# A change to a kernel

A Trainium2 kernel in raw Bass. Each change is traced through the code before it is run; then its result is given, and at the end why.

## The inputs

From the reference program:

~~~python
D_MODEL = 1024
BATCH = 1
SEQ = 256
DEPTH = 2
DEC_BATCH = 1
DEC_SEQ = 64
PAST_LEN = 128
CHUNK = 64
WINDOW = 128
HEAD_DIM = 64
SWA_HEADS = 8
SWA_KV_HEADS = 2
FOX_HEADS = 8
D_FF = 2816
CONV_W = 3
ROPE_THETA = 10000.0
Q_BLOCK = 128
LN_EPS = 1e-5
NEG = -1e30
ALPHA = (2.0 * DEPTH) ** 0.25
BETA = (8.0 * DEPTH) ** -0.25
SWA_Q = SWA_HEADS * HEAD_DIM
SWA_KV = SWA_KV_HEADS * HEAD_DIM
FOX_W = FOX_HEADS * HEAD_DIM
SIZES = [SWA_Q, SWA_KV, SWA_KV, FOX_W, FOX_W, FOX_W, FOX_HEADS, D_MODEL, D_MODEL]
SPLIT_AT = [int(v) for v in np.cumsum(SIZES)[:-1]]
D_IN = int(sum(SIZES))
V_COLS = [(SWA_Q + SWA_KV, SWA_Q + 2 * SWA_KV), (SWA_Q + 2 * SWA_KV + 2 * FOX_W, SWA_Q + 2 * SWA_KV + 3 * FOX_W)]
SCALE = HEAD_DIM ** -0.5
kernel_name = 'hybrid_swa_sink_fox_convffn_stream_step'
_drawn_inputs = setup_inputs
def setup_inputs(seed: int = 0) -> dict:
    key = jax.random.key(seed)
    ks = jax.random.split(key, 32)
    f32 = jnp.float32
    nrm = lambda k, shape, s: jax.random.normal(k, shape, f32) * s
    swa_rows = min(WINDOW, PAST_LEN)
    col_scale = jnp.ones((D_IN,), f32)
    for lo, hi in V_COLS:
        col_scale = col_scale.at[lo:hi].set(BETA)
    return {
        'x_prompt': nrm(ks[0], (BATCH, SEQ, D_MODEL), 1.0),
        'x_sample': nrm(ks[1], (DEC_BATCH, DEC_SEQ, D_MODEL), 1.0),
        'cache_swa_k': nrm(ks[2], (DEPTH, DEC_BATCH, swa_rows, SWA_KV_HEADS, HEAD_DIM), 1.0),
        'cache_swa_v': nrm(ks[3], (DEPTH, DEC_BATCH, swa_rows, SWA_KV_HEADS, HEAD_DIM), 1.0),
        'cache_fox_k': nrm(ks[4], (DEPTH, DEC_BATCH, PAST_LEN, FOX_HEADS, HEAD_DIM), 1.0),
        'cache_fox_v': nrm(ks[5], (DEPTH, DEC_BATCH, PAST_LEN, FOX_HEADS, HEAD_DIM), 1.0),
        'cache_fox_logf': jax.nn.log_sigmoid(1.0 + nrm(ks[6], (DEPTH, DEC_BATCH, PAST_LEN, FOX_HEADS), 1.0)),
        'state_conv': nrm(ks[7], (DEPTH, DEC_BATCH, CONV_W - 1, D_FF), 1.0),
        'w_in': nrm(ks[8], (DEPTH, D_MODEL, D_IN), D_MODEL ** -0.5) * col_scale,
        'b_f': 1.0 + nrm(ks[9], (DEPTH, FOX_HEADS), 0.1),
        'attn_sink': nrm(ks[10], (DEPTH, SWA_HEADS), 0.1),
        'w_pa': nrm(ks[11], (DEPTH, SWA_Q, D_MODEL), SWA_Q ** -0.5),
        'w_pb': nrm(ks[12], (DEPTH, FOX_W, D_MODEL), FOX_W ** -0.5),
        'w_o': nrm(ks[13], (DEPTH, D_MODEL, D_MODEL), D_MODEL ** -0.5) * BETA,
        'ln1_g': 1.0 + nrm(ks[14], (DEPTH, D_MODEL), 0.02),
        'ln1_b': nrm(ks[15], (DEPTH, D_MODEL), 0.02),
        'w_gate': nrm(ks[16], (DEPTH, D_MODEL, D_FF), D_MODEL ** -0.5),
        'w_up': nrm(ks[17], (DEPTH, D_MODEL, D_FF), D_MODEL ** -0.5) * BETA,
        'conv_w': nrm(ks[18], (DEPTH, CONV_W, D_FF), CONV_W ** -0.5),
        'conv_b': nrm(ks[19], (DEPTH, D_FF), 0.01),
        'w_down': nrm(ks[20], (DEPTH, D_FF, D_MODEL), D_FF ** -0.5) * BETA,
        'ln2_g': 1.0 + nrm(ks[21], (DEPTH, D_MODEL), 0.02),
        'ln2_b': nrm(ks[22], (DEPTH, D_MODEL), 0.02),
    }
def setup_inputs(seed=0):
    import zlib
    import numpy as np
    out = dict(_drawn_inputs(seed))
    spreads = {}
    factors = {'cache_fox_k': 4.098,
     'cache_fox_v': 2.743,
     'cache_fox_logf': 8.0,
     'state_conv': 3.173,
     'attn_sink': 64.0,
     'conv_b': 35.562}
    for name, (base, spread) in spreads.items():
        noise = np.random.default_rng([zlib.crc32(name.encode()), seed]).standard_normal(out[name].shape)
        drawn = base * np.exp(spread * noise) if base else spread * noise
        out[name] = __import__('jax').numpy.asarray(drawn.astype(out[name].dtype))
    for name, factor in factors.items():
        out[name] = (out[name] * factor).astype(out[name].dtype)
    return out
~~~

## The kernel

This version passes the check below. Parts that the changes do not touch are left out, as marked.

~~~python
from contextlib import ExitStack
import numpy as np
import concourse.bass as bass
from concourse import mybir
P = 128
F32, F32R, BF16 = mybir.dt.float32, mybir.dt.float32r, mybir.dt.bfloat16
ALU = mybir.AluOpType
ACT = mybir.ActivationFunctionType
AX = mybir.AxisListType
DM, TP, TS, DEPTH, PAST = 1024, 256, 64, 2, 128
HD, DFF, CONV = 64, 2816, 3
CHUNK = 64
# ... lines 13 to 15 left out
PART = (256 + 64) // 4
NEG = -1e30
THETA = 10000.0
TOK = TP + TS
KC = DM // P
FT = DFF // P
KEYS = TOK + PAST
KV = 10
NH = 8
PAIRS = 8
# ... lines 26 to 36 left out
SLOTS = 4
# ... lines 38 to 67 left out
for _u in UNITS:
    if _u is None:
        continue
    if _u[0] == "pab":
        TILES += [("pa", _u[1]), ("pb", _u[1])]
# ... lines 73 to 79 stand in the diff
    kind, i = tile
    return AT[("pab", i)] if kind in ("pa", "pb") else AT[("down", i, 2)] if kind == "down" else AT[tile]
SCHEDULE = {}
def at_unit(u, *step):
    SCHEDULE.setdefault(u, []).append(step)
KEY_TILES = [0, 2, 3, 4, 5]
TOP = -1
at_unit(TOP, "cache", 0)
at_unit(TOP, "cache", 1)
at_unit(TOP, "params", 0)
at_unit(3, "forget", 0)
at_unit(6, "logf", 0)
# ... lines 92 to 103 stand in the diff
    at_unit(_a, "soften", _p)
    at_unit(_a + 2, "turn", _p)
    at_unit(_a + 3, "values", _p)
for _k in range(2):
    at_unit(10 + 3 * _k, "sums", _k)
at_unit(AT[("pab", 2)], "root", 0)
at_unit(AT[("down", 0, 2)], "root", 1)
at_unit(AT[("wo", 1)], "shift", 0)
# ... lines 112 to 120 left out
for _u in range(TOP, NU):
    for _s, _i in SCHEDULE.get(_u, []):
# ... lines 123 to 128 left out
        USES += [(k, _i) for k in {"logf": (), "rope": (), "sums": (), "root": (), "soften": (), "scores": ("s2", "s0", "s1"), "turn": ("t0", "t1", "t2"),
# ... lines 130 to 132 left out
while len(USES) % 4:
    USES.append(None)
USE = {u: n for n, u in enumerate(USES) if u}
# ... lines 136 to 141 stand in the diff
    f = np.zeros((P, CF_ALL), np.float32)
    f[:, CF_ID:CF_ID + P] = np.eye(P)
# ... lines 144 to 146 left out
    pos = np.concatenate([np.arange(TP), PAST + np.arange(TS)]).astype(np.float32)
# ... lines 148 to 154 left out
    back = 2 * CHUNK
# ... lines 156 to 162 left out
def build(nc, A, O):
    (y_prompt, y_sample, p_swa_k, p_swa_v, p_fox_k, p_fox_v, p_logf, p_conv,
     s_swa_k, s_swa_v, s_fox_k, s_fox_v, s_logf, s_conv) = O
    with ExitStack() as ctx:
        def sb(name, shape, dt=F32):
            return ctx.enter_context(nc.sbuf_tensor(name, shape, dt))
        def sem(name):
            return ctx.enter_context(nc.semaphore(name))
# ... lines 171 to 185 left out
        kT = within("kT", 3 * PAIRS * TOK, [P, 5, KEYS])
        kv = within("kv", 3 * PAIRS * TOK + 5 * KEYS, [P, 3, KV * P])
# ... lines 188 to 205 left out
        logf = sb("logf", [NH, TOK])
# ... lines 207 to 211 left out
        logf_t = sb("logf_t", [P, 3, NH])
        stage = sb("stage", [P, 2, TP + P])
# ... lines 214 to 220 left out
        rden = sb("rden", [P, PAIRS, 5])
        EXT = TOK + 4
# ... lines 223 to 228 stand in the diff
        swapped = probs[:, 1, :].rearrange("p (k t) -> p k t", t=TOK)
        vectors = probs[:].rearrange("p a b -> p (a b)").rearrange("p (k t) -> p k t", t=TOK)
# ... lines 231 to 241 left out
        g_halves = conv[:].rearrange("p a b -> p (a b)")[:, 0:DM // 2]
        b_halves = a_ext[:].rearrange("p a b -> p (a b)")[:, 0:DM // 2]
# ... lines 244 to 246 left out
        id32 = cf[:, CF_ID:CF_ID + P]
        mean_w = cf[:, CF_MEAN:CF_MEAN + P]
# ... lines 249 to 254 stand in the diff
        tables_in, forget_in = sem("tables_in"), sem("forget_in")
        matrices_in = sem("matrices_in")
# ... lines 257 to 262 left out
        copied = sem("copied")
        a_gated, b_gated = sem("a_gated"), sem("b_gated")
        spare_done = sem("spare_done")
        cache_turned, logf_turned = sem("cache_turned"), sem("logf_turned")
# ... lines 267 to 270 left out
        z_ready, log_ready, logf_ready, f_ready = sem("z_ready"), sem("log_ready"), sem("logf_ready"), sem("f_ready")
        roped = sem("roped")
        kv_turned, keys_turned = sem("kv_turned"), sem("keys_turned")
# ... lines 274 to 288 left out
        tail_copied, tails_turned = sem("tail_copied"), sem("tails_turned")
# ... lines 290 to 294 left out
        rows_free = sem("rows_free")
        kv_stored, logf_stored, conv_stored, stored = (sem("kv_stored"), sem("logf_stored"), sem("conv_stored"),
# ... lines 297 to 299 left out
        gate_pass = sem("gate_pass")
        def n(l, k, per):
            return l * per + k
        def unit_n(l, u):
# ... lines 304 to 318 stand in the diff
                    "o": (o_split, n(l, i + 1, PAIRS) + 1), "shift": (shift_ready, n(l, i + 1, 2)),
                    "mean": (mean_copied, n(l, i + 1, 2)), "part": (mean_squared, n(l, i + 1, 2)),
                    "square": (var_ready, n(l, i + 1, 2))}[kind]
        def tile_released(l, tile):
            kind, i = tile
# ... lines 324 to 329 stand in the diff
        landed_at = []
        for u in range(NU):
# ... lines 332 to 335 left out
        COLUMNS = slice(P, P + 3)
        Y_PARTS = [(0, 0), (1, 0), (2, 0), (2, 1), (0, 1), (1, 1)]
        Y_BANKS = [bank[6], bank[7], bank[0], bank[1], bank[2], bank[3]]
        Y_SAMPLE, Y_PROMPT = [2, 3], [0, 1, 4, 5]
        def y_half(k):
            half = Y_PARTS[k][1]
            return slice(half * DM // 2, (half + 1) * DM // 2)
        def y_place(k):
            return y_rows[:, Y_PARTS[k][0], y_half(k)]
# ... lines 345 to 352 stand in the diff
            kind, _, c = UNITS[u]
            return (DOWN_CHUNKS[c][1] - DOWN_CHUNKS[c][0] if kind == "down" else KC) * P
        def small_inputs(queue, l):
            def load(dst, src):
                queue.dma_start(dst, src).then_inc(inputs_in[l], 16)
# ... lines 358 to 370 left out
        def _(sp):
            def columns(w, l, c0, width=P):
                return w[l].rearrange("(c p) e -> p c e", p=P)[:, :, c0:c0 + width]
            def x_quarter(q):
                cols = slice(q * DM // 4, (q + 1) * DM // 4)
                sp.dma_start(xin[:, 0:2, cols],
                             A["x_prompt"][0].rearrange("(t p) d -> p t d", p=P)[:, :, cols]).then_inc(x_in[q], 16)
                sp.dma_start(xin[0:TS, 2, cols], A["x_sample"][0][:, cols]).then_inc(x_in[q], 16)
            sp.dma_start(id32, A["const_f"][:, CF_ID:CF_ID + P]).then_inc(matrices_in, 16)
            x_quarter(0)
            x_quarter(1)
            for half in range(2):
                part = slice(half * KC // 2, (half + 1) * KC // 2)
                sp.dma_start(raw[:, 0, :].rearrange("p (c e) -> p c e", e=P)[:, part, :],
                             columns(A["w_in"], 0, C_KA)[:, part, :]).then_inc(first_in[half], 16)
# ... lines 386 to 391 stand in the diff
            for l in range(DEPTH):
                for u in range(NU):
                    if u == AHEAD and l > 0:
                        sp.wait_ge(o_split, n(l, 1, PAIRS))
                        sp.sem_inc(gate_pass, 1)
# ... lines 397 to 402 stand in the diff
                    slot = u % SLOTS
                    sp.wait_ge(lo_made, unit_n(l, u + 1))
                    sp.sem_inc(gate_pass, 1)
                    flat = raw[:, slot, :]
                    dst = flat.rearrange("p (c e) -> p c e", e=P)
                    if kind == "qa":
                        for g in range(2):
                            sp.dma_start(dst[:, :, g * HD:(g + 1) * HD],
                                         columns(A["w_in"], l, C_QA + (i + 4 * g) * HD, HD)).then_inc(landed[slot], 16)
                    elif kind == "pab":
# ... lines 413 to 416 left out
                        sp.dma_start(dst[:, 4:8, :], columns(A["w_pb"], l, i * P)).then_inc(landed[slot], 16)
# ... lines 418 to 421 left out
                    else:
# ... lines 423 to 426 left out
                        sp.dma_start(dst, columns(A[w], l, c0 + i * P)).then_inc(landed[slot], 16)
            for n_done, k in enumerate(Y_PROMPT):
                t = Y_PARTS[k][0]
                sp.wait_ge(y_done, n_done + 1)
                sp.dma_start(y_prompt[0, t * P:(t + 1) * P, y_half(k)], y_place(k)).then_inc(y_stored, 16)
            sp.wait_ge(y_stored, 96)
        @block.gpsimd
        def _(pool):
            def passed(wait_sem, value):
                pool.wait_ge(wait_sem, value)
                pool.sem_inc(gate_pass, 1)
# ... lines 438 to 440 left out
            for l in range(DEPTH):
                pool.dma_start(w_f[:, l, :, :], A["w_in"][l].rearrange("(c p) e -> p c e", p=P)[:, :, C_F:C_F + NH])\
# ... lines 443 to 445 left out
            nc.gpsimd.tensor_copy(cb[:], cb_wide).then_inc(masks_ready, 1)
            for l in range(DEPTH):
# ... lines 448 to 456 stand in the diff
                        pool.dma_start(dst_p[l, 0].rearrange("t h d -> t (h d)"), kv[:, 1, cols]).then_inc(kv_stored, 16)
                        pool.dma_start(dst_s[l, 0, keep:PAST].rearrange("t h d -> t (h d)"),
                                       kv[0:TS, 2, cols]).then_inc(kv_stored, 16)
                    else:
                        pool.dma_start(dst_p[l, 0].rearrange("(t p) h d -> p t (h d)", p=P),
                                       kv[:, 0:2, cols]).then_inc(kv_stored, 16)
                        pool.dma_start(dst_s[l, 0].rearrange("t h d -> t (h d)"),
                                       kv[0:TS, 2, cols]).then_inc(kv_stored, 16)
                def spread_forget(p):
                    out, at = bias[:, p % 2, :], 2 * (p - 4)
                    for hd in range(2):
                        pool.dma_start(out[:, 3 * P * hd:3 * P * (hd + 1)],
                                       f_rows[l, at + hd:at + hd + 1, 0:3 * P].to_broadcast([P, 3 * P])).then_inc(bias_in[p % 2], 16)
                        pool.dma_start(out[hd * TS:(hd + 1) * TS, 6 * P:],
                                       f_rows[l, at + hd:at + hd + 1, 3 * P:].to_broadcast([TS, TS + PAST])).then_inc(bias_in[p % 2], 16)
                def hide(p):
                    out = bias[:, p % 2, :]
                    pool.wait_ge(bias_in[p % 2], 64 * n(l, (p - 4) // 2 + 1, 2))
                    for hd in range(2):
                        part = out[:, 3 * P * hd:3 * P * (hd + 1)]
# ... lines 477 to 482 stand in the diff
                spread_forget(4)
                spread_forget(5)
                hide(4)
                hide(5)
                for p in (6, 7):
# ... lines 488 to 494 stand in the diff
                store_kv(p_swa_k, s_swa_k, 0, 1, True)
                store_kv(p_fox_k, s_fox_k, 2, 4, False)
                passed(tails_turned, n(l, 1, 1))
# ... lines 498 to 500 left out
                passed(logf_stored, 32 * n(l, 1, 1))
                passed(conv_stored, 32 * n(l, 1, 1))
                pool.sem_inc(rows_free, 1)
# ... lines 504 to 512 left out
            pool.wait_ge(kv_stored, 16 * STORES_KV * DEPTH)
            pool.wait_ge(logf_stored, 32 * DEPTH)
            pool.wait_ge(conv_stored, 32 * DEPTH)
            pool.wait_ge(stored, 32 * DEPTH)
        @block.tensor
        def _(pe):
            def claim(l, key):
                at = USE[key]
                back = at - 4
                while back >= 0 and USES[back] is None:
                    back -= 4
                if back >= 0:
                    pe.wait_ge(*released(l, USES[back]))
                elif l > 0:
                    last = len(USES) - 4 + at
                    while USES[last] is None:
                        last -= 4
                    pe.wait_ge(*released(l - 1, USES[last]))
                else:
                    for copied_by in x_copied:
                        pe.wait_ge(copied_by, KC // 2)
                return bank[4 + at % 4]
# ... lines 535 to 539 left out
            def products(out, slot, n_chunks, hi, lo, k0, begin, end, ready=None, c0=0):
                for c in range(n_chunks):
# ... lines 542 to 546 left out
                    mm = pe.matmul(out, wl, hi[:, k0 + c, :], start=False, stop=end and c == n_chunks - 1)
                return mm
            def group(l, u0, count):
# ... lines 550 to 552 left out
                for c in range(KC):
# ... lines 554 to 559 left out
                    for k, out in enumerate(outs):
                        mm = pe.matmul(out, w_hi[:, (u0 + k) % SLOTS, c, :], act_lo[:, c, :], start=False,
                                       stop=c == KC - 1)
                        if c == KC - 1:
                            mm.then_inc(unit_used, 1)
            def unit(l, u):
# ... lines 566 to 574 left out
                if kind == "pab":
                    for part, k0 in (("pa", 0), ("pb", 4)):
                        out = claim_tile(l, (part, i))
                        mm = products(out[:, 0:TOK], slot, 4, o_hi, o_lo, k0, True, True, ready, c0=k0)
                elif kind == "down":
                    k0, k1 = DOWN_CHUNKS[c]
                    out = claim_tile(l, ("down", i)) if c == 0 else bank[TILE[("down", i)] % 4]
                    mm = products(out[:, 0:TOK], slot, k1 - k0, h_hi, h_lo, k0, c == 0, c == 2, ready)
                else:
                    out = claim_tile(l, (kind, i))
                    mm = products(out[:, 0:TOK], slot, KC, act_hi, act_lo, 0, True, True, ready)
                mm.then_inc(unit_used, credit(u))
            def done(mm):
                mm.then_inc(spare_done, 1)
            def turned(out, src):
                rows, cols = src.shape
                if cols == P:
                    return pe.transpose(out, src, id32[0:rows, 0:rows])
                return pe.matmul(out, src, id32[0:rows, 0:rows], start=True, stop=True)
            def settled():
                pe.sem_inc(gate_pass, 1)
            def step(l, kind, i):
# ... lines 597 to 602 left out
                elif kind == "cache" and i == 0:
                    pe.wait_ge(inputs_in[l], 16 * LANDED_INPUTS)
                    b = claim(l, ("cache", 0))
                    for t in range(4):
                        mm = turned(b[:, t * P:(t + 1) * P], kcache[:, (t + 1) * P:(t + 2) * P])
                    done(mm)
                elif kind == "cache":
                    b = claim(l, ("cache", 1))
                    turned(b[:, 0:P], kcache[:, 0:P])
                    done(turned(b[0:NH, P:2 * P], lf_cache[:]))
                elif kind == "forget":
                    pe.wait_ge(forget_in, 16 * DEPTH)
                    b = claim(l, ("forget", 0))
                    settled()
                    for c in range(KC):
                        g = c % 4
# ... lines 619 to 632 stand in the diff
                            spread_rstd(l, 0)
                        step(l, "kv", t)
                elif kind == "kv":
                    b = claim(l, ("kv", i))
                    if i == 0:
                        pe.wait_ge(roped, n(l, 1, 5))
# ... lines 639 to 645 stand in the diff
                elif kind == "scores":
                    scores(l, i)
                elif kind == "turn":
                    pe.wait_ge(probs_ready, n(l, i + 1, PAIRS))
                    pr = probs[:, i % 2, :]
                    for hd in range(2):
                        b = claim(l, (f"t{hd}", i))
                        for k in range(3):
                            c0 = 3 * P * hd + k * P
                            mm = turned(b[:, k * P:(k + 1) * P], pr[:, c0:c0 + P])
# ... lines 656 to 667 left out
                elif kind == "norm":
# ... lines 669 to 674 left out
                    def by_part(out, src, start):
                        for g in range(4):
                            mm = pe.matmul(out[32 * g:32 * (g + 1), 0:PART], mean_w[:, 0:32],
# ... lines 678 to 691 left out
            def last_norm():
                l, i = DEPTH - 1, 1
                def part_sums(out, src, first):
                    for t in range(3):
                        c0 = t * P if t < 2 else TOK - P
                        mm = pe.matmul(out[32 * t:32 * (t + 1), 0:P], mean_w[:, 0:32], src[:, c0:c0 + P], start=first,
# ... lines 698 to 704 left out
                def turn_part(k, chunks=range(KC // 2)):
                    t, half = Y_PARTS[k]
                    c0 = t * P if t < 2 else TP - half * TS
                    for c in chunks:
                        at = (half * KC // 2 + c) * TOK + c0
                        mm = turned(Y_BANKS[k][:, c * P:(c + 1) * P], flat[:, at:at + P])
                    if c == KC // 2 - 1:
                        mm.then_inc(y_turned, 1)
# ... lines 713 to 729 left out
                pe.wait_ge(tails_turned, n(l, 1, 1))
# ... lines 731 to 735 left out
            def spread_rstd(l, i):
                pe.wait_ge(rstd_ready, n(l, i + 1, 2))
                out = rstd_bank(i)
                for g in range(4):
                    mm = pe.matmul(out[:, g * PART:(g + 1) * PART], id32[:, 32 * g:32 * g + 1].to_broadcast([P, P]),
                                   part_rstd, start=True, stop=True)
                mm.then_inc(rstd_spread, 1)
            def scores(l, p):
                fox = p >= 4
                if fox:
                    pe.wait_ge(copied, n(l, COPIED[("qb", p - 4)], N_COPIED))
                else:
                    pe.wait_ge(roped, n(l, p + 2, 5))
# ... lines 749 to 751 left out
                for hd in range(2):
                    mm = pe.matmul(b[hd * HD:(hd + 1) * HD, 0:TS + PAST], q_alone[:, p % 4, hd, :], k[:, TP:KEYS],
# ... lines 754 to 759 left out
                for hd, b in enumerate(outs):
                    rows = slice(hd * HD, (hd + 1) * HD)
                    pe.matmul(b[:, 0:P], qT[rows, p, 0:P], k[rows, 0:P], start=True, stop=False)
                for hd, b in enumerate(outs):
                    rows = slice(hd * HD, (hd + 1) * HD)
                    mm = pe.matmul(b[:, P:3 * P], qT[rows, p, P:TP], k[rows, 0:TP], start=False, stop=True)
                    done(mm)
# ... lines 767 to 773 stand in the diff
                settled()
                f = 6 + p - 4 if fox else 1
                sample = P
                steps = [(lambda v, vc: kv[:, 0, v], lambda hd: probs_t[:, hd, 0:2 * P], 0, TP, True, False),
                         (lambda v, vc: kv[:, 1, v], lambda hd: probs_t[:, hd, 2 * P:3 * P], P, TP, False, True),
                         (lambda v, vc: vcache[:, vc], lambda hd: probs_t[:, 2, hd * TS:(hd + 1) * TS], TP, TOK, False,
# ... lines 780 to 782 left out
                for values_of, probs_of, c0, c1, start, stop in steps:
                    for hd in range(2):
# ... lines 785 to 787 left out
                        mm = pe.matmul(b[rows, c0:c1], values_of(v, vc), probs_of(hd), start=start, stop=stop,
# ... lines 789 to 793 left out
            def turn_x(o):
                pe.wait_ge(x_in[o // 2], 32)
                if o >= len(X_BANKS):
                    back = o - len(X_BANKS)
                    pe.wait_ge(x_copied[back % 2], back // 2 + 1)
                for t in range(3):
                    w = P if t < 2 else TS
                    mm = turned(X_BANKS[o % len(X_BANKS)][:, t * P:t * P + w], xin[0:w, t, o * P:(o + 1) * P])
                done(mm)
            def first_products(k0):
                for k in (k0, k0 + 1):
# ... lines 805 to 809 left out
                    mm = pe.matmul(out, wl, act_hi[:, k, :], start=False, stop=k == KC - 1)
# ... lines 811 to 846 left out
        def _(act):
            sc = nc.scalar
            chain = [0]
            def link(ins):
                chain[0] += 1
                ins.then_inc(act_chain, 1)
# ... lines 853 to 861 left out
            def tile_wait(l, tile):
                act.wait_ge(unit_used, SLOTS + unit_n(l, last_unit(tile) + 1))
                return bank[TILE[tile] % 4]
            def after(l, u):
                kind, i, c = UNITS[u]
                if kind in ("qa", "qb"):
                    b = tile_wait(l, (kind, i))
                    if kind == "qa":
                        swap(l, i + 1, b, SCALE)
                    if kind == "qb":
                        for hd in range(2):
                            rows = slice(hd * HD, (hd + 1) * HD)
                            sc.activation(q_alone[rows, i, hd, :], b[rows, TP:TOK], ACT.Copy, scale=SCALE)
                    sc.activation(qT[:, i + (4 if kind == "qb" else 0), :], b[:, 0:TOK], ACT.Copy,
                                  scale=SCALE).then_inc(copied, 1)
# ... lines 877 to 892 stand in the diff
                                  scale=0.5).then_inc(copied, 1)
                elif kind == "gate":
                    b = tile_wait(l, ("gate", i))
                    e = a_ext[:, i % 2, :]
                    if i >= 2:
                        act.wait_ge(conv_done, n(l, i - 1, FT))
                    sc.copy(e[:, 2:2 + TP], b[:, 0:TP])
                    sc.copy(e[:, 4 + TP:4 + TOK], b[:, TP:TOK]).then_inc(copied, 1)
                    act.wait_ge(copied, n(l, COPIED[("gate", i)], N_COPIED))
# ... lines 902 to 908 left out
                elif kind == "up":
                    act.wait_ge(conv_done, n(l, i + 1, FT))
                    sc.activation(conv[:, i % 2, :], conv[:, i % 2, :], ACT.Gelu_apprx_tanh).then_inc(gelu_done, 1)
# ... lines 912 to 915 left out
            def swap(l, i, b, scale):
                if i >= 3:
                    act.wait_ge(roped, n(l, i - 2, 5))
                for p0 in range(0, P, HD // 2):
                    other = p0 + HD // 2 if p0 % HD == 0 else p0 - HD // 2
                    sc.activation(swapped[p0:p0 + HD // 2, i % 3, :], b[other:other + HD // 2, 0:TOK], ACT.Copy,
                                  scale=scale)
# ... lines 923 to 932 left out
            def h_part(l, j):
# ... lines 934 to 936 left out
                sc.copy(h_hi[:, j, :], hf[:, j % 2, :]).then_inc(h_hi_made, 1)
            def keys_out(l, t):
                b, v = spare(l, ("kv", t))
                act.wait_ge(spare_done, v)
                sc.copy(kv[:, 0:2, t * P:(t + 1) * P], b[:, 0:2 * P].rearrange("p (t c) -> p t c", t=2))
                sc.copy(kv[0:TS, 2, t * P:(t + 1) * P], b[0:TS, 2 * P:3 * P]).then_inc(keys_turned, 1)
            def step(l, kind, i):
                if kind == "forget":
                    b, v = spare(l, ("forget", 0))
                    act.wait_ge(spare_done, v)
                    act.wait_ge(inputs_in[l], 16 * LANDED_INPUTS)
                    sc.activation(fz[:], b[0:NH, 0:TOK], ACT.Identity, bias=b_f[:])
                    sc.copy(fe[:], b[32:32 + NH, 0:TOK]).then_inc(z_begun, 1)
                elif kind == "logf":
                    act.wait_ge(z_ready, n(l, 1, 1))
# ... lines 952 to 954 left out
                elif kind == "scores":
                    pr = probs[:, i % 2, :]
                    for n_done, g in enumerate(IN_ORDER):
# ... lines 958 to 960 left out
                        ins = sc.activation(part, part, ACT.Exp, bias=nmax[:, i, g:g + 1], scale=-1.0,
                                            accum_out=den[:, i, g:g + 1])
                        if g in (1, 3, 4):
                            ins.then_inc(exp_done, 1)
# ... lines 965 to 967 left out
                elif kind == "turn":
                    if i > 0:
                        act.wait_ge(spare_done, spare(l, ("o", i - 1))[1])
# ... lines 971 to 1033 left out
            def first_hi_half(half):
                part = slice(half * KC // 2, (half + 1) * KC // 2)
                act.wait_ge(first_in[half], 16)
                ins = sc.copy(w_hi[:, 0, part, :], raw[:, 0, :].rearrange("p (c e) -> p c e", e=P)[:, part, :])
                if half == 0:
                    ins.then_inc(first_hi, 1)
                else:
                    ins.then_inc(hi_made, credit(0))
# ... lines 1042 to 1079 left out
            for half in range(2):
                act.dma_start(y_sample[0][:, half * DM // 2:(half + 1) * DM // 2],
                              y_samples[half * TS:(half + 1) * TS, :]).then_inc(y_stored, 16)
        @block.vector
        def _(dve):
            ve = nc.vector
            chain = [0]
            def link(ins):
                chain[0] += 1
                ins.then_inc(dve_chain, 1)
# ... lines 1090 to 1097 left out
            def tile_wait(l, tile):
                dve.wait_ge(unit_used, SLOTS + unit_n(l, last_unit(tile) + 1))
                return bank[TILE[tile] % 4]
            def after(l, u):
                kind, i, c = UNITS[u]
                if kind == "pab":
                    b = tile_wait(l, ("pa", i))
                    dve.wait_ge(copied, n(l, COPIED[("gb", i)], N_COPIED))
# ... lines 1106 to 1109 left out
                    b = tile_wait(l, ("pb", i))
                    gb = gates[:, KC + i, :]
                    ve.scalar_tensor_tensor(gb, gb, 1.0, b[:, 0:TOK], ALU.add, ALU.mult).then_inc(b_gated, 1)
                    dve.wait_ge(b_gated, n(l, i + 1, KC))
# ... lines 1114 to 1119 stand in the diff
                    e, cv = a_ext[:, i % 2, :], conv[:, i % 2, :]
                    if i == 0:
                        history(l, 0)
# ... lines 1123 to 1125 left out
                    for s, last in ((0, TP), (1, TOK + 2)):
# ... lines 1127 to 1134 left out
                elif kind == "up":
                    b = tile_wait(l, ("up", i))
# ... lines 1137 to 1149 left out
            def norm_tile(l, kind, norm, o):
# ... lines 1151 to 1159 left out
                b = tile_wait(l, (kind, o))
# ... lines 1161 to 1189 left out
            def step(l, kind, i):
                if kind == "params":
                    b, v = spare(l, ("params", 0))
                    dve.wait_ge(spare_done, v)
# ... lines 1194 to 1200 left out
                elif kind == "cache" and i == 0:
                    b, v = spare(l, ("cache", 0))
                    dve.wait_ge(spare_done, v)
                    ve.tensor_copy(kT[:, 1:5, TOK:KEYS],
                                   b[:, 0:4 * P].rearrange("p (t c) -> p t c", t=4)).then_inc(cache_turned, 1)
                elif kind == "cache":
                    b, v = spare(l, ("cache", 1))
                    dve.wait_ge(spare_done, v)
                    ve.tensor_copy(kT[:, 0, TOK:KEYS], b[:, 0:P])
                    ve.tensor_copy(logf_c[:], b[0:NH, P:2 * P]).then_inc(cache_turned, 1)
                    dve.wait_ge(cache_turned, n(l, 2, 2))
                elif kind == "forget":
                    b, _ = spare(l, ("forget", 0))
                    dve.wait_ge(z_begun, n(l, 1, 1))
                    link(ve.tensor_tensor(fz[:], fz[:], fe[:], ALU.add))
                    link(ve.tensor_tensor(fz[:], fz[:], b[64:64 + NH, 0:TOK], ALU.add))
# ... lines 1217 to 1222 stand in the diff
                    if l > 0:
                        dve.wait_ge(bias_ready, 4 * l)
                    cache0 = P + TOK
                    link(ve.tensor_tensor_scan(fsum[:, P:P + TP], ones8[:], logf[:, 0:TP], 0.0, ALU.mult, ALU.add))
                    link(ve.tensor_tensor_scan(fsum[:, cache0:NF], ones8[:, 0:PAST], logf_c[:], 0.0, ALU.mult,
                                               ALU.add))
                elif kind == "sums" and i == 1:
                    cache0 = P + TOK
# ... lines 1231 to 1242 stand in the diff
                    dve.wait_ge(copied, n(l, COPIED[("ka", 0) if i == 0 else ("qa", i - 1)], N_COPIED))
                    if i > 0:
                        dve.wait_ge(roped, n(l, i, 5))
# ... lines 1246 to 1248 left out
                    if i > 0:
                        for hd in range(2):
                            rows = slice(hd * HD, (hd + 1) * HD)
# ... lines 1252 to 1264 stand in the diff
                        dve.wait_ge(spare_done, spare(l, ("t2", i - 2))[1])
                    if i >= 4:
                        dve.wait_ge(bias_ready, n(l, i - 3, 4))
                    for g in IN_ORDER:
                        key, c0, w = GROUPS[g]
                        b, v = spare(l, (f"s{key}", i))
                        if g in (0, 2, 4):
                            dve.wait_ge(spare_done, v)
# ... lines 1273 to 1282 left out
                elif kind == "soften":
# ... lines 1284 to 1288 left out
                    for g, (key, c0, w) in enumerate(GROUPS):
                        pr = probs[:, i % 2, 3 * P * key + c0:3 * P * key + c0 + w]
                        ins = ve.tensor_scalar(pr, pr, rden[:, i, g:g + 1], None, ALU.mult)
                    ins.then_inc(probs_ready, 1)
                elif kind == "turn":
                    if i > 0:
                        dve.wait_ge(spare_done, spare(l, ("o", i - 1))[1])
                    b, v = spare(l, ("t1", i))
                    dve.wait_ge(spare_done, v)
# ... lines 1298 to 1398 left out
            def first_lo_half(half):
# ... lines 1400 to 1404 left out
                ins = ve.tensor_tensor(w_lo[:, 0, part, :], raw[:, 0, :].rearrange("p (c e) -> p c e", e=P)[:, part, :],
# ... lines 1406 to 1463 left out
    arrays, A, O = {}, {}, []
# ... lines 1465 to 1473 left out
~~~

## The check

Each version is built for the chip and then run in the instruction-level simulator with its race detector on. The run must end, and the outputs must be finite and agree with the reference within bounds. A version can fail by a data race, a semaphore race, a deadlock, NaN or inf, wrong values, a read of memory that it has not written, or a refusal by the build. The simulator fills memory that was never written with NaN and refuses most reads of bytes that still belong to an earlier tile.

## Change 1, to the kernel above

~~~diff
--- before.py
+++ after.py
@@ -73,7 +73,7 @@
     elif _u[0] != "down" or _u[2] == 0:
         TILES.append(_u[:2])
 TILE = {t: n for n, t in enumerate(TILES)}
-BY_SCALAR = ("ka", "va", "qa", "kb", "vb", "qb", "ga", "gb", "gate")
+BY_SCALAR = ("ka", "qa", "kb", "qb", "ga", "gb", "gate")
 COPIED = {t: n + 1 for n, t in enumerate([t for t in TILES if t[0] in BY_SCALAR])}
 N_COPIED = len(COPIED)
 def last_unit(tile):
@@ -92,12 +92,8 @@
 at_unit(2, "rope", 0)
 at_unit(3, "rope", 1)
 at_unit(4, "rope", 2)
-at_unit(9, "logft", 0)
-at_unit(4, "kv", 1)
 at_unit(5, "rope", 3)
 at_unit(6, "rope", 4)
-for _t in range(4):
-    at_unit(14 + _t, "kv", 6 + _t)
 for _p in range(PAIRS):
     _a = 8 + 3 * _p
     at_unit(_a, "scores", _p)
@@ -136,6 +132,9 @@
 USED = {u: n + 1 for n, u in enumerate(u for u in USE if u[0] not in ("part", "square"))}
 N_USES = len(USED)
 KV_TILES = [("ka", 0), ("va", 0)] + [("kb", t) for t in range(4)] + [("vb", t) for t in range(4)]
+V_TILES = [1, 6, 7, 8, 9]
+V_AWAY = {6: 0, 18: 1, 19: 2, 20: 3, 21: 4}
+V_BACK = {8: 0, 19: 1, 20: 2, 21: 3, 22: 4}
 LANDED_INPUTS = 12
 STORES_KV = 8
 def constants():
@@ -223,6 +222,7 @@
         a_ext = sb("a_ext", [P, 2, EXT])
         conv = sb("conv", [P, 2, EXT - 2])
         hf = stage[:, :, 0:TOK]
+        v_blocks = [stage[:, 1, 0:TOK], conv[:, 0, 0:TOK], conv[:, 1, 0:TOK], a_ext[:, 0, 4:EXT], a_ext[:, 1, 4:EXT]]
         tails = sb("tails", [P, 4 * FT])
         tails_t = sb("tails_t", [4 * FT, P])
         merged_a = probs_t[:].rearrange("p a b -> p (a b)")[:, 0:2 * TOK].rearrange("p (a b) -> p a b", a=2)
@@ -249,6 +249,10 @@
         cos, sin = cf[:, CF_COS:CF_COS + TOK], cf[:, CF_SIN:CF_SIN + TOK]
         cb_wide = kv[:].rearrange("p a b -> p (a b)")[:, 0:CB_ALL]
         f_rows = nc.dram_tensor("f_rows", (DEPTH, NH, NF), F32, kind="Internal").ap()
+        v_rows = nc.dram_tensor("v_rows", (DEPTH, len(V_TILES), TOK, P), F32, kind="Internal").ap()
+        v_turned, v_zeroed = sem("v_turned"), sem("v_zeroed")
+        v_away = [sem(f"v_away{k}") for k in range(len(V_TILES))]
+        v_back = [sem(f"v_back{k}") for k in range(len(V_TILES))]
         f_stored = sem("f_stored")
         bias_in, bias_ready = [sem("bias_in0"), sem("bias_in1")], sem("bias_ready")
         masks_in, masks_ready = sem("masks_in"), sem("masks_ready")
@@ -304,15 +308,11 @@
             return l * NU + u
         def rstd_bank(i):
             return bank[(TILE[("gate", 1)] + 1) % 4 if i == 0 else 3]
-        def values_count(i):
-            return 1 if i == 1 else i - 4
         def released(l, key):
             kind, i = key
             return {"params": (params_ready, n(l, 1, 1)), "cache": (cache_turned, n(l, i + 1, 2)),
                     "forget": (z_ready, n(l, 1, 1)),
-                    "logft": (logf_turned, n(l, 1, 1)),
-                    "kv": (keys_turned, n(l, KEY_TILES.index(i) + 1, 5)) if i in KEY_TILES
-                    else (kv_turned, n(l, values_count(i), 5)), "tails": (tails_turned, n(l, 1, 1)),
+                    "kv": (keys_turned, n(l, KEY_TILES.index(i) + 1, 5)), "tails": (tails_turned, n(l, 1, 1)),
                     "s2": (masked, n(l, 5 * i + 1, 5 * PAIRS)), "s0": (masked, n(l, 5 * i + 3, 5 * PAIRS)),
                     "s1": (masked, n(l, 5 * i + 5, 5 * PAIRS)), "t0": (turned_act, n(l, 2 * i + 1, 2 * PAIRS)),
                     "t1": (turned_dve, n(l, i + 1, PAIRS)), "t2": (turned_act, n(l, 2 * i + 2, 2 * PAIRS)),
@@ -324,6 +324,7 @@
             if kind in BY_SCALAR:
                 return copied, n(l, COPIED[tile], N_COPIED)
             return {"pa": (a_gated, n(l, i + 1, KC)), "pb": (b_gated, n(l, i + 1, KC)),
+                    "va": (v_turned, n(l, 1, 5)), "vb": (v_turned, n(l, i + 2, 5)),
                     "wo": (r_ready, n(l, i + 1, 2 * KC)), "down": (r_ready, n(l, KC + i + 1, 2 * KC)),
                     "up": (h_ready, n(l, i + 1, FT))}[kind]
         per_slot = [0] * SLOTS
@@ -345,8 +346,6 @@
         y_samples = y_rows[:, 2, 0:DM // 2]
         X_BANKS = bank[3:8]
         block = ctx.enter_context(nc.Block())
-        def value_stage(i):
-            return 1 if i == 1 else i % 2
         def spare(l, key):
             return bank[4 + USE[key] % 4], FIRST + n(l, USED[key], N_USES)
         def width(u):
@@ -386,6 +385,19 @@
             sp.sem_inc(landed[0], 16)
             x_quarter(2)
             x_quarter(3)
+            def blocks_away(l, k):
+                sp.wait_ge(v_turned, n(l, k + 1, len(V_TILES)))
+                sp.sem_inc(gate_pass, 1)
+                for a in range(4):
+                    sp.dma_start(v_rows[l, k, :, 32 * a:32 * (a + 1)].rearrange("(b i) j -> i b j", i=32),
+                                 v_blocks[k][32 * a:32 * (a + 1), :].rearrange("i (b j) -> i b j", j=32))\
+                        .then_inc(v_away[k], 16)
+            def values_back(l, k):
+                cols = slice(V_TILES[k] * P, (V_TILES[k] + 1) * P)
+                sp.wait_ge(v_away[k], 64 * n(l, 1, 1))
+                sp.sem_inc(gate_pass, 1)
+                sp.dma_start(kv[:, 0:2, cols], v_rows[l, k, 0:TP].rearrange("(t p) d -> p t d", p=P)).then_inc(v_back[k], 16)
+                sp.dma_start(kv[0:TS, 2, cols], v_rows[l, k, TP:TOK]).then_inc(v_back[k], 16)
             def cached_values(l):
                 for cols, name in ((slice(0, P), "cache_swa_v"), (slice(P, 5 * P), "cache_fox_v")):
                     sp.dma_start(vcache[:, cols], A[name][l, 0].rearrange("t h d -> t (h d)")).then_inc(vcache_in, 16)
@@ -397,6 +409,10 @@
                         small_inputs(sp, l)
                     if u == AHEAD + 2:
                         cached_values(l)
+                    if u in V_AWAY:
+                        blocks_away(l, V_AWAY[u])
+                    if u in V_BACK:
+                        values_back(l, V_BACK[u])
                     if UNITS[u] is None or (l, u) == (0, 0):
                         continue
                     kind, i, c = UNITS[u]
@@ -448,9 +464,6 @@
                 keep = PAST - TS
                 pool.dma_start(s_swa_k[l, 0, 0:keep], A["cache_swa_k"][l, 0, TS:PAST]).then_inc(stored, 16)
                 pool.dma_start(s_swa_v[l, 0, 0:keep], A["cache_swa_v"][l, 0, TS:PAST]).then_inc(stored, 16)
-                passed(logf_turned, n(l, 1, 1))
-                pool.dma_start(p_logf[l, 0].rearrange("(t p) h -> p t h", p=P), logf_t[:, 0:2, :]).then_inc(logf_stored, 16)
-                pool.dma_start(s_logf[l, 0], logf_t[0:TS, 2, :]).then_inc(logf_stored, 16)
                 def store_kv(dst_p, dst_s, f0, nf, window_only):
                     cols = slice(f0 * P, (f0 + nf) * P)
                     if window_only:
@@ -477,6 +490,12 @@
                         nc.gpsimd.tensor_tensor(part, cb[:, CB_FOX:CB_FOX + 3 * P], part, ALU.subtract)
                     part = out[:, 6 * P:]
                     nc.gpsimd.tensor_tensor(part, cb[:, CB_SMP:CB_ALL], part, ALU.subtract).then_inc(bias_ready, 1)
+                passed(z_ready, n(l, 1, 1))
+                if l == 0:
+                    pool.wait_ge(masks_ready, 1)
+                for f in V_TILES:
+                    ins = nc.gpsimd.memset(kv[TS:P, 2, f * P:(f + 1) * P], 0.0)
+                ins.then_inc(v_zeroed, 1)
                 passed(f_ready, n(l, 1, 1))
                 pool.dma_start(f_rows[l], fsum[:]).then_inc(f_stored, 16)
                 passed(f_stored, 16 * n(l, 1, 1))
@@ -488,7 +507,11 @@
                     passed(masked, n(l, 5 * (p - 2) + 5, 5 * PAIRS))
                     spread_forget(p)
                     hide(p)
-                passed(kv_turned, n(l, 5, 5))
+                passed(logf_ready, n(l, 1, 1))
+                pool.dma_start(p_logf[l, 0].rearrange("t h -> h t"), logf[:, 0:TP]).then_inc(logf_stored, 16)
+                pool.dma_start(s_logf[l, 0].rearrange("t h -> h t"), logf[:, TP:TOK]).then_inc(logf_stored, 16)
+                for k in range(len(V_TILES)):
+                    passed(v_back[k], 32 * n(l, 1, 1))
                 store_kv(p_swa_v, s_swa_v, 1, 1, True)
                 store_kv(p_fox_v, s_fox_v, 6, 4, False)
                 passed(keys_turned, n(l, 5, 5))
@@ -619,14 +642,6 @@
                         mm = pe.matmul(b[32 * g:32 * g + NH, 0:TOK], w_f[:, l, c, :], xT[:, c, :], start=c < 4,
                                        stop=c >= 4)
                     done(mm)
-                elif kind == "logft":
-                    pe.wait_ge(logf_ready, n(l, 1, 1))
-                    b = claim(l, ("logft", 0))
-                    settled()
-                    for t in range(3):
-                        w = P if t < 2 else TS
-                        mm = turned(b[0:w, t * NH:(t + 1) * NH], logf[:, t * P:t * P + w])
-                    done(mm)
                 elif kind == "keys":
                     for k, t in enumerate(KEY_TILES):
                         if k == 2:
@@ -639,7 +654,7 @@
                         src = kT[:, 0, :]
                     else:
                         pe.wait_ge(copied, n(l, COPIED[KV_TILES[i]], N_COPIED))
-                        src = kT[:, i - 1, :] if 2 <= i < 6 else stage[:, value_stage(i), :]
+                        src = kT[:, i - 1, :]
                     for t in range(3):
                         mm = turned(b[:, t * P:(t + 1) * P], src[:, t * P:(t + 1) * P])
                     done(mm)
@@ -767,7 +782,8 @@
             def values(l, p):
                 fox = p >= 4
                 pe.wait_ge(vcache_in, 32 * n(l, 1, 1))
-                pe.wait_ge(kv_turned, n(l, values_count(6 + p - 4) if fox else 1, 5))
+                pe.wait_ge(v_zeroed, n(l, 1, 1))
+                pe.wait_ge(v_back[p - 3 if fox else 0], 32 * n(l, 1, 1))
                 pe.wait_ge(turned_act, n(l, 2 * p + 2, 2 * PAIRS))
                 pe.wait_ge(turned_dve, n(l, p + 1, PAIRS))
                 b = claim(l, ("o", p))
@@ -877,16 +893,10 @@
                 elif kind == "kb":
                     b = tile_wait(l, (kind, i))
                     sc.copy(kT[:, 1 + i, 0:TOK], b[:, 0:TOK]).then_inc(copied, 1)
-                elif kind in ("ka", "va", "vb"):
+                elif kind == "ka":
                     b = tile_wait(l, (kind, i))
-                    k = 0 if kind == "ka" else value_stage(1 if kind == "va" else 6 + i)
-                    if kind == "vb":
-                        back = ("kv", 6 + i - 2) if i >= 2 else ("kv", 1)
-                        act.wait_ge(spare_done, spare(l, back)[1])
-                        act.wait_ge(roped, n(l, 1, 5))
-                    if kind == "ka":
-                        swap(l, 0, b, 1.0)
-                    sc.copy(stage[:, k, 0:TOK], b[:, 0:TOK]).then_inc(copied, 1)
+                    swap(l, 0, b, 1.0)
+                    sc.copy(stage[:, 0, 0:TOK], b[:, 0:TOK]).then_inc(copied, 1)
                 elif kind in ("ga", "gb"):
                     b = tile_wait(l, (kind, i))
                     sc.activation(gates[:, i + (KC if kind == "gb" else 0), :], b[:, 0:TOK], ACT.Tanh,
@@ -1114,6 +1124,10 @@
                     ve.tensor_tensor(ma, ma, gb, ALU.add).then_inc(m_ready, 1)
                     if i > 0:
                         merged_lo(l, i - 1)
+                elif kind in ("va", "vb"):
+                    k = 0 if kind == "va" else i + 1
+                    b = tile_wait(l, (kind, i))
+                    ve.transpose(v_blocks[k], b[:, 0:TOK]).then_inc(v_turned, 1)
                 elif kind == "wo" or (kind == "down" and c == 2):
                     norm_tile(l, kind, 0 if kind == "wo" else 1, i)
                 elif kind == "gate":
@@ -1217,6 +1231,7 @@
                     ve.tensor_tensor(fz[:], fz[:], b[96:96 + NH, 0:TOK], ALU.add).then_inc(z_ready, 1)
                 elif kind == "logf":
                     dve.wait_ge(log_ready, n(l, 1, 1))
+                    dve.wait_ge(rows_free, n(l, 1, 1))
                     ve.scalar_tensor_tensor(logf[:], fz[:], 0.0, fe[:], ALU.min, ALU.subtract).then_inc(logf_ready, 1)
                 elif kind == "sums" and i == 0:
                     dve.wait_ge(logf_ready, n(l, 1, 1))
@@ -1231,12 +1246,6 @@
                     link(ve.tensor_tensor_scan(fsum[:, P + TP:cache0], ones8[:, 0:TS], logf[:, TP:TOK],
                                                fsum[:, NF - 1:NF], ALU.mult, ALU.add))
                     ve.tensor_copy(fsum[:, 0:P], fsum[:, P:2 * P]).then_inc(f_ready, 1)
-                elif kind == "logft":
-                    b, v = spare(l, ("logft", 0))
-                    dve.wait_ge(spare_done, v)
-                    dve.wait_ge(rows_free, n(l, 1, 1))
-                    ve.tensor_copy(logf_t[:, 0:2, :], b[:, 0:2 * NH].rearrange("p (t h) -> p t h", t=2))
-                    ve.tensor_copy(logf_t[0:TS, 2, :], b[0:TS, 2 * NH:3 * NH]).then_inc(logf_turned, 1)
                 elif kind == "rope":
                     x = stage[:, 0, 0:TOK] if i == 0 else qT[:, i - 1, :]
                     out = kT[:, 0, 0:TOK] if i == 0 else qT[:, i - 1, :]
@@ -1252,13 +1261,6 @@
                             ve.tensor_tensor(q_alone[rows, i - 1, hd, :], roped_a[rows, TP:TOK], roped_b[rows, TP:TOK],
                                              ALU.add)
                     ve.tensor_tensor(out, roped_a[:], roped_b[:], ALU.add).then_inc(roped, 1)
-                elif kind == "kv":
-                    b, v = spare(l, ("kv", i))
-                    dve.wait_ge(spare_done, v)
-                    if i == 1:
-                        dve.wait_ge(masks_ready, 1)
-                    ve.tensor_copy(kv[:, 0:3, i * P:(i + 1) * P],
-                                   b[:, 0:3 * P].rearrange("p (t c) -> p t c", t=3)).then_inc(kv_turned, 1)
                 elif kind == "scores":
                     dve.wait_ge(masks_ready, 1)
                     if i >= 2:
~~~

### Trace

1. The diff, hunk by hunk.
 - `BY_SCALAR` loses "va" and "vb", so `COPIED` and `N_COPIED` are renumbered.
 - The schedule loses "logft", "kv" 1 and "kv" 6 to 9, so `USES` shrinks.
 - `V_TILES`, `V_AWAY` and `V_BACK` are new tables.
 - `v_blocks` names five views: `stage[:,1]`, two of `conv`, two of `a_ext`.
 - New DRAM `v_rows` [2,5,320,128]; new semaphores `v_turned`, `v_zeroed`, `v_away[5]`, `v_back[5]`.
 - `released` and `tile_released` change their entries; `value_stage` goes.
 - SP gains `blocks_away` and `values_back`.
 - GpSimd stores logf transposed from `logf`, zeroes `kv[TS:P,2,V]`, and waits `v_back` before the V stores.
 - PE loses the "logft" and V "kv" steps; `values` waits `v_zeroed` and `v_back`.
 - ACT loses the va/vb copies. DVE gains `ve.transpose`, moves `rows_free` to "logf", and loses the "logft" and "kv" steps with their waits.

2. Layout of the new path. The Trainium skill's VectorE page says the transpose works on separate 32x32 blocks. For bank value V[d,t] with d=32a+j, t=32b+i, the block result sits at partition 32a+i, column 32b+j. `blocks_away` for a=0 moves partitions 0:32 viewed "i (b j) -> i b j" into rows 32b+i, columns 0+j. For a=3 it uses partitions 96:128 and columns 96:128. 320/32 = 10 blocks, exact. So `v_rows[l,k,t,d]` holds V by token, and `values_back` puts tokens 0..255 in `kv[:,0:2]` and 256..319 in `kv[0:64,2]`. The values are right. The source is PSUM and the writer VectorE, which may read it; DMA touches only SBUF and DRAM.

3. Counts. `v_turned` rises once per tile: va gives 1, vb0..vb3 give 2..5 in layer 0, and 6..10 in layer 1. `n(l,k+1,5)` for k=0, 2, 4 gives 1, 3, 5, and `n(1,5,5)` = 10. `tile_released` asks va for 1 and vb i for i+2: equal. Each `v_away[k]` gets 4 x 16 = 64 per layer and is awaited at 64, 128. Each `v_back[k]` gets 32 per layer and is awaited at 32, 64. `values` takes index 0 for p<4 and p-3 = 1..4 for p=4..7, which matches V tiles 6..9. Counts agree.

4. Are the borrowed blocks free? `conv` and `a_ext` are written by "gate" later in the layer. PE's `values` for p=7 waits `v_back[4]`, which SP issues only after `v_away[4]` is full; the four pairs p=4..7 cover k=1..4. Attention output precedes `wo`, the norm and "gate", so ACT's `sc.copy(e[:, 2:2 + TP], ...)` comes after the DMA reads. `stage[:,1]` is next used as `hf`, later still. In layer 1 the DVE transposes follow `tile_wait` on units that consume layer 0's FFN output. These views close on printed dependencies.

5. Could SP stop on itself? At u=6 it waits `v_turned` >= 1 before loading unit 6. Of SP's loads, the tile va and the DVE order up to it need only ones that come before u=6. The unit list and the main DVE loop are left out, so how far DVE splits ahead of `after` for u=18..21 cannot be settled here. No printed line makes a cycle.

6. The zero rows of `kv`. The old DVE copy wrote `kv[:, 0:3]` for all 128 partitions from the bank. Now DMA writes 64 rows of t=2, and GpSimd memsets rows 64..127 for five V tiles; `v_zeroed` follows the last memset and `values` waits 1 or 2. Is completion of the first four covered by an increment on the fifth? Each core serves its own 16 partitions in order, per the GPSIMD page, and the fifth instruction completes when all cores are done. Covered. The key tiles keep their `keys_out` path.

7. Logf. The stores now read `logf` on GpSimd after `logf_ready`, and the next layer's overwrite waits `rows_free`, raised after `passed(logf_stored, ...)`. The same value was awaited at "logft" before, so the initial increment lies in left-out lines; moving the wait from unit 9 to unit 6 asks nothing that happens later than the previous layer's end. The strided DRAM side costs 8 x 256 element descriptors, below the page limit.

8. Now the waits that left with the removed DVE block. It read: `if i == 1: dve.wait_ge(masks_ready, 1)` before the first write into `kv`. Its reason is `cb_wide = kv[:].rearrange(...)[:, 0:CB_ALL]`, which GpSimd reads in `nc.gpsimd.tensor_copy(cb[:], cb_wide).then_inc(masks_ready, 1)`. Which writers of `kv` wait on it now? The memset does, by `pool.wait_ge(masks_ready, 1)` at l=0. The other new writer is SP's `values_back`, first called as `values_back(0, 0)`.

9. Do the bytes meet? For k=0 the columns are 128:256 of t=0, so flat columns 128..255 on all partitions. `CB_ALL` covers at least `CB_FOX:CB_FOX+3*P` and the 192 columns `CB_SMP:CB_ALL`, 576 or more. The range 128..255 lies inside the staged mask.

10. Does another chain order them? `values_back` at u=8 waits only `v_away[0]` >= 64. That follows `v_turned` >= 1, which follows DVE's transpose of va, which follows `unit_used`. DVE's printed `masks_ready` wait is in "scores", first scheduled at unit 8. SP reached u=8 through `lo_made` for units up to 7, which by the `SLOTS` offset concerns unit 3's split, before that step. PE's `forget_in` concerns a weight DMA, not the tensor copy. GpSimd's `v_zeroed` is awaited by PE in `values`, not by SP. `z_ready` flows from DVE to GpSimd, the wrong direction. No printed edge runs from the tensor copy to the SP DMA. Different engines are unordered without a semaphore, as the Trainium skill's overview says.

11. Weighing. Arithmetic, counts and the borrowed buffers hold. The SP lookahead and the strided store remain unsettled but show no fault. The missing edge between GpSimd's read of `cb_wide` and SP's write of `kv[:, 0, 128:256]` exists on every schedule of layer 0, whichever finishes first in time, and a race detector should report it. The forecast is a data race on `kv`; a left-out wait ordering SP or va's path behind `masks_ready` is the only thing that would lift it.

Verdict before the run: it fails with a data race (chance of passing: 14 in 100).

### Result

The version was refused by the build.

~~~text
ValueError: Your last dimension for out_6 ap.ap=[[1, 8], [8, 256]] isn't contiguous! This results in O(n) DMAs for 1 element each. Fix or silence with `dma_start(..., allow_slow_non_contiguous=True)` or `with nc.allow_non_contiguous_dma(reason=...)`, which add [1, 1] padding
  line 1473, in kernel: build(nc, A, O)
  line 449, in build: @block.gpsimd
  line 511, in _: pool.dma_start(p_logf[l, 0].rearrange("t h -> h t"), logf[:, 0:TP]).then_inc(logf_stored, 16)
~~~

## Trying a fix

The build refuses `p_logf[l, 0].rearrange("t h -> h t")`. In `[[1, 8], [8, 256]]` the outer dimension is 8 heads at step 1 and the last is 256 tokens at step 8, so each token is a single-element transfer. The change set this off by dropping "logft" and storing straight from `logf`. The `s_logf` store has the same slip. A repair must supply tokens on partitions, so that 8 heads are contiguous on both sides. A VectorE block transpose would need 32 partitions and `logf` has 8, so the TensorE step into `logf_t` returns; the V path keeps its DRAM route. The `rows_free` wait in "logf" still precedes the `logf_t` write. Steps 8 to 10 also found SP's write of `kv` unordered after the read of `cb_wide`; a `masks_ready` wait in `values_back` supplies that.

~~~diff
--- before.py
+++ after.py
@@ -95,4 +95,5 @@
 at_unit(5, "rope", 3)
 at_unit(6, "rope", 4)
+at_unit(9, "logft", 0)
 for _p in range(PAIRS):
     _a = 8 + 3 * _p
@@ -313,4 +314,5 @@
             return {"params": (params_ready, n(l, 1, 1)), "cache": (cache_turned, n(l, i + 1, 2)),
                     "forget": (z_ready, n(l, 1, 1)),
+                    "logft": (logf_turned, n(l, 1, 1)),
                     "kv": (keys_turned, n(l, KEY_TILES.index(i) + 1, 5)), "tails": (tails_turned, n(l, 1, 1)),
                     "s2": (masked, n(l, 5 * i + 1, 5 * PAIRS)), "s0": (masked, n(l, 5 * i + 3, 5 * PAIRS)),
@@ -395,4 +397,5 @@
             def values_back(l, k):
                 cols = slice(V_TILES[k] * P, (V_TILES[k] + 1) * P)
+                sp.wait_ge(masks_ready, 1)
                 sp.wait_ge(v_away[k], 64 * n(l, 1, 1))
                 sp.sem_inc(gate_pass, 1)
@@ -508,7 +511,7 @@
                     spread_forget(p)
                     hide(p)
-                passed(logf_ready, n(l, 1, 1))
-                pool.dma_start(p_logf[l, 0].rearrange("t h -> h t"), logf[:, 0:TP]).then_inc(logf_stored, 16)
-                pool.dma_start(s_logf[l, 0].rearrange("t h -> h t"), logf[:, TP:TOK]).then_inc(logf_stored, 16)
+                passed(logf_turned, n(l, 1, 1))
+                pool.dma_start(p_logf[l, 0].rearrange("(t p) h -> p t h", p=P), logf_t[:, 0:2, :]).then_inc(logf_stored, 16)
+                pool.dma_start(s_logf[l, 0], logf_t[0:TS, 2, :]).then_inc(logf_stored, 16)
                 for k in range(len(V_TILES)):
                     passed(v_back[k], 32 * n(l, 1, 1))
@@ -642,4 +645,12 @@
                         mm = pe.matmul(b[32 * g:32 * g + NH, 0:TOK], w_f[:, l, c, :], xT[:, c, :], start=c < 4,
                                        stop=c >= 4)
+                    done(mm)
+                elif kind == "logft":
+                    pe.wait_ge(logf_ready, n(l, 1, 1))
+                    b = claim(l, ("logft", 0))
+                    settled()
+                    for t in range(3):
+                        w = P if t < 2 else TS
+                        mm = turned(b[0:w, t * NH:(t + 1) * NH], logf[:, t * P:t * P + w])
                     done(mm)
                 elif kind == "keys":
@@ -1247,4 +1258,9 @@
                                                fsum[:, NF - 1:NF], ALU.mult, ALU.add))
                     ve.tensor_copy(fsum[:, 0:P], fsum[:, P:2 * P]).then_inc(f_ready, 1)
+                elif kind == "logft":
+                    b, v = spare(l, ("logft", 0))
+                    dve.wait_ge(spare_done, v)
+                    ve.tensor_copy(logf_t[:, 0:2, :], b[:, 0:2 * NH].rearrange("p (t h) -> p t h", t=2))
+                    ve.tensor_copy(logf_t[0:TS, 2, :], b[0:TS, 2 * NH:3 * NH]).then_inc(logf_turned, 1)
                 elif kind == "rope":
                     x = stage[:, 0, 0:TOK] if i == 0 else qT[:, i - 1, :]
~~~

Both logf stores now end in a contiguous run of 8, and `logf_turned` counts one per layer. `masks_ready` comes early on GpSimd and depends on nothing that SP does in its unit loop, so its wait closes the `kv` race without a cycle. The risks are the renumbered bank rotation with "logft" back, the `ve.transpose` call on a 128 by 320 PSUM view, which the build had not reached, and reuse of `kv`, `conv` or `stage` across layers behind left-out waits. Those weigh heavily, so passing is somewhat less likely than not. Chance of passing: 42 in 100.

The patched version was refused by the build.

~~~text
ValueError: 1 is not in list
  line 673, in step: scores(l, i)
  line 784, in scores: outs.append(claim(l, (f"s{hd}", p)))
  line 551, in claim: pe.wait_ge(*released(l, USES[back]))
  line 317, in released: "kv": (keys_turned, n(l, KEY_TILES.index(i) + 1, 5)), "tails": (tails_turned, n(l, 1, 1)),
~~~

### A second try, on top of the first

The first fault is gone: the build passes the logf stores and reaches `scores`, where a second fault shows that the first one hid. `released` builds its whole dictionary before `[kind]` picks an entry, so `KEY_TILES.index(i)` runs for keys of every kind. `claim` for a score bank looks four uses back, and that use has i = 1. `KEY_TILES` is `[0, 2, 3, 4, 5]`, so `index(1)` raises "1 is not in list", whatever the kind is. The old entry was guarded by `if i in KEY_TILES else`, and the change dropped the guard together with `values_count`. Indices 6 and 7 of later pairs would fail alike. The repair makes the lookup only for kind "kv"; every "kv" use still scheduled is likely a key tile, and a wrong one would still raise.

~~~diff
--- before.py
+++ after.py
@@ -315,5 +315,5 @@
                     "forget": (z_ready, n(l, 1, 1)),
                     "logft": (logf_turned, n(l, 1, 1)),
-                    "kv": (keys_turned, n(l, KEY_TILES.index(i) + 1, 5)), "tails": (tails_turned, n(l, 1, 1)),
+                    "kv": (keys_turned, n(l, KEY_TILES.index(i) + 1 if kind == "kv" else 0, 5)), "tails": (tails_turned, n(l, 1, 1)),
                     "s2": (masked, n(l, 5 * i + 1, 5 * PAIRS)), "s0": (masked, n(l, 5 * i + 3, 5 * PAIRS)),
                     "s1": (masked, n(l, 5 * i + 5, 5 * PAIRS)), "t0": (turned_act, n(l, 2 * i + 1, 2 * PAIRS)),
~~~

For kind "kv" the count is unchanged, and for every other kind the entry is built with 0 and never picked, so the lookup no longer raises and no wait changes. The build then reaches the rest of TensorE and the `ve.transpose` calls on VectorE. A refusal there, a cycle between SP's `v_turned` waits and the weight slots, or an unordered reuse of `kv` in layer 1 could still show, so the odds stay near even. Chance of passing: 46 in 100.

The patched version passed the check.

The run confirms that both refusals are gone and the outputs agree; the patched version was not run on a chip. The patch cures both. It gives up the direct logf stores: "logft" on TensorE and VectorE returns. The first try said that a repair must put tokens on partitions, which is too strict: the message also offers `allow_slow_non_contiguous=True`. Its claim that `masks_ready` depends on nothing that SP does in its unit loop rests on left-out lines, since the load behind `masks_in` is not printed. The `masks_ready` wait was never run without, so the race stays unproven. `rows_free` could move back to "logft", since the stores read `logf_t` again. That every "kv" use is a key tile was guessed from left-out lines.

## Why change 1 failed

The rule that decides the case comes from the message: in a raw Bass kernel like this one, a DMA whose last dimension is not contiguous is refused unless the call or an enclosing context allows it. The Trainium skill's DMA page gives the reason, one descriptor per element. Before the change, `logf_t` protected both stores, with h last at step 1.

The second fault's rule is Python's: a dictionary literal evaluates every entry before `[kind]` selects one. The dropped `if i in KEY_TILES` had kept the lookup from seeing a foreign index.

On a chip. The build refuses this version, so no program exists and nothing reaches a chip.

The trace in hindsight. Step 7 went wrong. It wrote "The strided DRAM side costs 8 x 256 element descriptors, below the page limit". The count is right, but it was compared only with a descriptor limit, and the builder was assumed to accept a stepped last dimension. The 65,535 limit is stated for the SP and Activation queues, while this DMA is issued by GpSimd. Step 11 repeated the error when it wrote that the strided store showed no fault.

Step 3 checked the counts in `tile_released`, but no step examined the eagerly built dictionary in `released`. Reading a key such as `("s2", 1)` through it shows the list lookup failing.

The race of steps 8 to 11 was never tested: the build stopped first, and the first try already added the `masks_ready` wait that the patched version keeps. Forecasting that race as the outcome was wrong, because a build refusal precedes any simulation.

To carry over. When a change turns a DMA's DRAM side with a rearrange, write out its [step, count] pairs and check that the last step is 1, or that the call allows a slow transfer, before counting descriptors. When a guard is dropped from a dictionary built on every call, evaluate each entry for every key passed in.
